# A change to a kernel

A Trainium2 kernel in raw Bass. Each change is traced through the code before it is run; then its result is given, and at the end why.

## The inputs

From the reference program:

~~~python
D_MODEL = 1024
BATCH = 1
SEQ = 256
DEPTH = 2
CHUNK = 64
Q_BLOCK = 128
EPS = 1e-6
ML_HEADS = 4
ML_HD = 256
ML_W = ML_HEADS * ML_HD
ML_CONV = 4
GLA_HEADS = 4
GLA_DK = 64
GLA_DV = 128
GLA_WK = GLA_HEADS * GLA_DK
GLA_W = GLA_HEADS * GLA_DV
GLA_RANK = 16
GLA_TAU = 16.0
DSA_HEADS = 4
DSA_HD = 128
DSA_W = DSA_HEADS * DSA_HD
IDX_HEADS = 8
IDX_DIM = 64
TOPK_MAX = 256
REL_BUCKETS = 32
REL_MAX_DIST = 128
D_MIX = ML_W + GLA_W + DSA_W
COLUMN_LAYOUT = (
    ('ml_q', ML_W), ('ml_k', ML_W), ('ml_v', ML_W), ('ml_o', ML_W), ('ml_z', ML_W),
    ('ml_i', ML_HEADS), ('ml_f', ML_HEADS),
    ('gla_q', GLA_WK), ('gla_k', GLA_WK), ('gla_v', GLA_W), ('gla_a', GLA_RANK), ('gla_r', GLA_W),
    ('dsa_q', DSA_W), ('dsa_k', DSA_W), ('dsa_v', DSA_W), ('dsa_z', DSA_W),
    ('idx_q', IDX_HEADS * IDX_DIM), ('idx_k', IDX_DIM), ('idx_w', IDX_HEADS),
)
N_IN = sum(width for _, width in COLUMN_LAYOUT)
DEPTH_2 = 1
D_FF = 2816
A_HEADS = 8
A_HEAD_DIM = 64
def setup_inputs(seed=0):
    out = dict(first_inputs(seed))
    for name, value in second_inputs(seed + 1).items():
        if name != "x":
            out[name + "_2"] = value
    return out
def setup_inputs(seed=0):
    import zlib
    import numpy as np
    out = dict(_drawn_inputs(seed))
    spreads = {}
    factors = {'ml_conv_b': 6.504,
     'ml_b_i': 64.0,
     'ml_norm_g': 4.247,
     'gla_b_a': 8.0,
     'gla_norm_g': 6.184,
     'dsa_q_g': 8.0,
     'dsa_k_g': 8.0,
     'rel_bias': 3.843,
     'ffn1_norm_2': 3.202,
     'mix_norm_2': 3.166,
     'gmlp_ln_g_2': 8.0,
     'gmlp_ln_b_2': 51.002,
     'gmlp_b_s_2': 4.285,
     'b_gate_2': 8.0,
     'ffn2_norm_2': 3.488}
    for name, (base, spread) in spreads.items():
        noise = np.random.default_rng([zlib.crc32(name.encode()), seed]).standard_normal(out[name].shape)
        drawn = base * np.exp(spread * noise) if base else spread * noise
        out[name] = jnp.asarray(drawn.astype(out[name].dtype))
    for name, factor in factors.items():
        out[name] = (out[name] * factor).astype(out[name].dtype)
    return out
~~~

## The kernel

This version passes the check below. Parts that the changes do not touch are left out, as marked.

~~~python
from contextlib import ExitStack
import numpy as np
import concourse.bass as bass
from concourse import mybir
F32 = mybir.dt.float32
F32R = mybir.dt.float32r
I32 = mybir.dt.int32
ALU = mybir.AluOpType
ACT = mybir.ActivationFunctionType
AX_X = mybir.AxisListType.X
P = 128
D = 1024
T = 256
# ... lines 14 to 18 left out
SLOT = 1024
# ... lines 20 to 72 left out
C_ID, C_ONE, C_TRI = 0, P, 2 * P
# ... lines 74 to 99 left out
def build(nc, d, out):
    ctx = ExitStack()
    with ctx:
# ... lines 103 to 119 left out
        rms = sb("rms", [P, 1024])
        iw = sb("iw", [P, 2, 8])
# ... lines 122 to 137 left out
        gat = sb("gat", [P, 1536])
# ... lines 139 to 150 left out
        rows = mq[:, 6, :]
# ... lines 152 to 159 left out
        gate = gat[:, :].rearrange("p (r t) -> p r t", r=6)
        G_I, G_F, G_E, G_CUM, G_M, G_FM = range(6)
        G_LF, G_A = G_F, G_I
# ... lines 163 to 168 left out
        def branch(k, part):
            return ys[:, k, part, :] if k < 4 else xs[:, k - 4, part, :]
# ... lines 171 to 182 left out
        ps = [ctx.enter_context(nc.psum_tensor(f"ps{b}", [P, 512], F32)) for b in range(8)]
# ... lines 184 to 189 left out
        def xn_ps(k):
            return ps[4 + k // 2][:, k % 2 * T:(k % 2 + 1) * T]
        bias_rows = nc.dram_tensor("bias_rows", [4, P, HOT], F32)
        ident = const[:, C_ID:C_ID + P]
        ones = const[:, C_ONE:C_ONE + P]
# ... lines 195 to 201 stand in the diff
        conv_out conv_e mqk_in ms mp mp_sum mnum num_ev den den_sq hsq hsq_sum hssq hvar hrms
        sum_out x_new ffn_e ffn_h a_ps a_max a_e a_p a_T a_T_ev a_pv a_pv_ev
        at_done m_pads wT_in wT_cut ln_in ge_t ge_e ln_v ln_r vln sg sg_done merged stored""".split()
        S = {n: sem(n) for n in names}
        slot_in = [sem(f"slot_in{s}") for s in range(RAW)]
        lo = [sem(f"lo{s}") for s in range(RAW)]
        x_in = [sem(f"x_in{c}") for c in range(2)]
        def both(r):
            return r.rearrange("p (o t) -> p o t", o=1).broadcast_to((P, 2, T))
        block = ctx.enter_context(nc.Block())
        @block.sync
        def _(sp):
# ... lines 214 to 229 left out
            def load_forget_weights(it):
                if it:
                    sp.wait_ge(S["gl_ps"], it)
# ... lines 233 to 257 left out
            for k in (0, 2, 6, 4):
                if k == 6:
                    sp.wait_ge(S["last_f"], 1)
# ... lines 261 to 265 left out
        def _(pool):
            step = Steps(pool, S["pool_steps"])
            def split(p, reg=0, per=0):
                g = p + RING
                if not on_vector(p):
                    pool.wait_ge(S["hi"], reg * per + (g + 1))
                    for a in range(0, SLOT, SLOT // 2):
                        part = slice(a, a + SLOT // 2)
# ... lines 274 to 293 left out
            for it in range(LAYERS):
                def decay_mask(h):
                    pool.wait_ge(S["dec_e"], it * 4 + h + 1)
                    pool.tensor_tensor(dec[:, h, 0:P], dec[:, h, 0:P], tri, ALU.mult)
                    pool.tensor_tensor(dec[:, h, 2 * P:3 * P], dec[:, h, 2 * P:3 * P], tri,
                                       ALU.mult).then_inc(S["dec_m"], 1)
# ... lines 300 to 309 left out
                jobs = {31: [(decay_mask, 0)], 33: [(decay_mask, 1)], 35: [(decay_mask, 2)],
# ... lines 311 to 341 left out
            pool.wait_ge(S["end_xg"], 8)
            pool.wait_ge(S["end_sb"], 1)
            pool.tensor_tensor(xn[:, KT - 2:KT, :], xn[:, KT - 2:KT, :], both(rms[:, 0:T]), ALU.mult)\
                .then_inc(S["last_f"], 1)
        @block.scalar
        def _(act):
# ... lines 348 to 368 left out
            def squares(n):
                for b in range(4):
                    act.wait_ge(S["x_new"], n * N_UPDATES + (b + 1))
                    act.activation(ps[3][:, :] if b == 0 else sqs[:, b * 512:(b + 1) * 512],
                                   x[:, 2 * b:2 * b + 2, :].rearrange("p a t -> p (a t)"), ACT.Square)\
                        .then_inc(S["sq"], 1)
            def early(n, g, col, ks=range(KT)):
                for k in ks:
# ... lines 377 to 380 left out
                    act.activation(xs[:, k, 0, :], x[:, k, :], ACT.Identity, scale=g[:, col + k:col + k + 1])\
                        .then_inc(S["u_hi"], 1)
            def factor(n):
                inverse_root(n, var_ps, rms[:, 0:T], S["var0"], n + 1, S["rms0"])
            def norm(n, g, col, used):
                for k in range(KT):
                    act.wait_ge(S["x_f"], n * (KT // 2) + (k // 2 + 1))
                    if k < KT - 1:
                        act.wait_ge(S["xs_free"], n * (KT - 1) + (k + 1))
# ... lines 390 to 410 left out
            for it in range(LAYERS):
                act.wait_ge(S["par_in"], it * 16 + 16)
                def row_results():
                    act.wait_ge(S["early"], it * EARLY + 1)
# ... lines 415 to 417 left out
                def early_result(r):
                    act.wait_ge(S["early"], it * EARLY + r + 1)
# ... lines 420 to 455 left out
                def gate_softplus():
                    act.wait_ge(S["gatef"], it + 1)
                    step(act.activation(gate[0:4, G_E, :], gate[0:4, G_E, :], ACT.Exp, scale=-1.0))
                    act.activation(gate[0:4, G_E, :], gate[0:4, G_E, :], ACT.Ln, bias=1.0).then_inc(S["gateln"], 1)
# ... lines 460 to 464 left out
                def forget_gate():
                    act.wait_ge(S["gl_ps"], it + 1)
# ... lines 467 to 481 left out
                def decay_top(h):
                    act.wait_ge(S["rows"], it * 4 + h + 1)
                    act.activation(emr[:, h, :], ps[6 + h % 2][:, T:2 * T], ACT.Exp, scale=-1.0).then_inc(S["emr_in"], 1)
                def decay(h):
                    act.wait_ge(S["dec_d"], it * 4 + h + 1)
                    act.activation(dec[:, h, :], dec[:, h, :], ACT.Exp, scale=-1.0).then_inc(S["dec_e"], 1)
# ... lines 488 to 521 left out
                def rows_hi():
                    act.wait_ge(S["arow"], it * 3 + 3)
# ... lines 524 to 585 left out
                jobs = {8: [(forget_gate,), (index_relu, 0)], 9: [(index_relu, 1)],
# ... lines 587 to 645 left out
            def ffn(at, n, h_done, last):
                def gate_tanh(f):
                    act.wait_ge(S["ffn_t"], h_done + f + 1)
# ... lines 649 to 720 left out
            def branch_hi(k):
                if k < 4:
                    act.wait_ge(S["a_pv_ev"], k + 1)
                else:
                    act.wait_ge(S["sg_done"], k - 3)
                    act.wait_ge(S["xs_free"], (LAYERS + 1) * (KT - 1) + k - 3)
# ... lines 727 to 745 left out
            for r in range(M_EARLY):
                act.wait_ge(S["early"], LAYERS * EARLY + r + 1)
# ... lines 748 to 778 left out
            def end_square(a, b):
                act.wait_ge(S["end_x"], a // 2 + 1 if b - a == 2 else a - 2)
                act.activation(sqs[:, a * T:b * T], x[:, a:b, :].rearrange("p a t -> p (a t)"), ACT.Square)\
                    .then_inc(S["end_sq"], 1)
            def end_gain(k):
                act.activation(xn[:, k, :], x[:, k, :], ACT.Identity, scale=gains2[:, U_FIN + k:U_FIN + k + 1])\
                    .then_inc(S["end_xg"], 1)
# ... lines 786 to 794 left out
            act.wait_ge(S["end_var"], 1)
            step(act.activation(rms[:, 512:514], var[:, 0:2], ACT.Ln))
            act.activation(rms[:, 512:514], rms[:, 512:514], ACT.Exp, scale=-0.5).then_inc(S["end_rms"], 1)
            for k in range(5, 8):
                end_gain(k)
            act.wait_ge(S["end_ps"], 2)
            act.activation(rms[:, 0:T], ps[6][:, 0:T], ACT.Copy).then_inc(S["end_sb"], 1)
        @block.vector
        def _(dve):
            step = Steps(dve, S["dve_steps"])
            tt, ts, stt = dve.tensor_tensor, dve.tensor_scalar, dve.scalar_tensor_tensor
# ... lines 806 to 811 left out
            def mean_square(dst, src, n, done):
                ts(dst, src, 1.0 / n, EPS, ALU.mult, ALU.add).then_inc(done, 1)
            def split(p, reg=0, per=0):
                g = p + RING
                if on_vector(p):
                    dve.wait_ge(S["hi"], reg * per + (g + 1))
                    tt(ring[:, g % RING, 1, :], raw[:, g % RAW, :], ring[:, g % RING, 0, :].bitcast(F32),
                       ALU.subtract).then_inc(lo[g % RAW], 1)
            def early_lo(n, g, col, first=False, ks=range(KT)):
                for k in ks:
                    dve.wait_ge(S["u_hi"], n * KT + (k + 1))
# ... lines 823 to 825 left out
                    stt(xs[:, k, 1, :], x[:, k, :], g[:, col + k:col + k + 1], xs[:, k, 0, :].bitcast(F32),
                        ALU.mult, ALU.subtract).then_inc(S["u_lo"], 1)
            def add_squares(n):
                for b in range(1, 4):
                    dve.wait_ge(S["sq"], n * 4 + b + 1)
# ... lines 831 to 834 left out
                ins.then_inc(S["sq_sum"], 1)
            def factor(n, copy=False):
                dve.wait_ge(S["ssq"], n + 1)
                mean_square(var_ps, ps[4][:, 0:T], D, S["var0"])
                dve.wait_ge(S["rms0"], n + 1)
                v, r = var_ps, rms[:, 0:T]
# ... lines 841 to 845 left out
            def times_factor(dst, bank, scale):
                n = dst.shape[0]
                return stt(dst, ps[bank][0:n, 0:T], -0.5 * scale, rms[0:n, 0:T], ALU.mult, ALU.mult)\
                    .then_inc(S["early"], 1)
# ... lines 850 to 858 left out
            def norm_lo(n, g, col):
                for k in range(KT):
                    dve.wait_ge(S["x_hi"], n * KT + (k // 2 * 2 + 2))
                    stt(xs[:, k, 1, :], xn_ps(k), g[:, col + k:col + k + 1], xs[:, k, 0, :].bitcast(F32),
                        ALU.mult, ALU.subtract).then_inc(S["x_lo"], 1)
            def split_y(src, at, count):
                dve.wait_ge(S["y_hi"], count)
                tt(ys[:, at, 1, :], src, ys[:, at, 0, :].bitcast(F32), ALU.subtract).then_inc(S["y_lo"], 1)
# ... lines 867 to 878 left out
            step(ts(gains[:, V_G:V_MG], par[:, V_G:V_MG], -0.5, None, ALU.mult))
# ... lines 880 to 887 left out
            for it in range(LAYERS):
                def rows_lo():
                    dve.wait_ge(S["rows_hi"], it * 2 + 2)
                    rows2 = gate[0:4, G_M:G_FM + 1, :].rearrange("p r t -> p (r t)")
                    tt(rows_r[32:36, :], rows2, rows_r[0:4, :].bitcast(F32), ALU.subtract).then_inc(S["rows_lo"], 1)
                def mixer_gains():
                    dve.wait_ge(S["par2_in"], 16)
                    ts(gains2[:, 0:U_GAINS], par2[:, 0:U_GAINS], -0.5, None, ALU.mult)
                    step(ts(gains2[:, U_B:U_END], par2[:, U_B:U_END], 0.5, None, ALU.mult))
                def layer_gains():
                    for a, b, by in ((V_MG, V_GG, -0.125), (V_GG, V_DQ, -0.25)):
                        ts(gains[:, a:b], par[:, a:b], by, None, ALU.mult)
# ... lines 900 to 903 left out
                def gate_abs():
                    evacuated(0)
                    stt(gate[0:4, G_E, :], gate[0:4, G_F, :], -1.0, gate[0:4, G_F, :], ALU.mult, ALU.max).then_inc(S["gatef"], 1)
                def gate_scan():
                    dve.wait_ge(S["gateln"], it + 1)
                    step(stt(gate[0:4, G_LF, :], gate[0:4, G_F, :], 0.0, gate[0:4, G_E, :], ALU.min, ALU.subtract))
                    step(dve.tensor_tensor_scan(gate[0:4, G_CUM, :], gate[0:4, G_LF, :], gate[0:4, G_LF, :], 0.0,
                                                ALU.add, ALU.min))
                    tt(gate[0:4, G_A, :], gate[0:4, G_I, :], gate[0:4, G_CUM, :], ALU.subtract).then_inc(S["arow"], 1)
                    dve.wait_ge(S["arow"], it * 3 + 1)
                    dve.tensor_tensor_scan(gate[0:4, G_M, :], gate[0:4, G_A, :], gate[0:4, G_A, :], 0.0,
# ... lines 915 to 920 stand in the diff
                        .then_inc(S["gateT_ev"], 1)
# ... lines 922 to 928 stand in the diff
                    for e in range(2):
                        h = 2 * p + e
                        dve.wait_ge(S["idx_relu"], it * 8 + h + 1)
                        for k, (a, b) in enumerate(((0, P), (P, 3 * P))):
                            src, w = ps[4 + 2 * (p % 2) + e][:, a:b], iw[:, k, h:h + 1]
                            if h == 0:
                                ins = ts(score[:, a:b], src, w, None, ALU.mult)
# ... lines 936 to 942 left out
                def forget_abs():
                    dve.wait_ge(S["gl_x"], it + 1)
                    stt(gs[:, 1, :], gs[:, 0, :], -1.0, gs[:, 0, :], ALU.mult, ALU.max).then_inc(S["gl_abs"], 1)
                def forget_scan():
                    dve.wait_ge(S["gl_ln"], it + 1)
                    step(stt(gs[:, 0, :], gs[:, 0, :], 0.0, gs[:, 1, :], ALU.min, ALU.subtract))
# ... lines 949 to 962 left out
                def penalty():
                    step(ts(score[:], score[:], (BARRED + TAKEN) / 2, -NEG, ALU.is_gt, ALU.mult))
                def decay(h):
                    dve.wait_ge(S["emr_in"], it * 4 + h + 1)
                    ts(dec[:, h, 0:T], ps[6 + h % 2][:, 0:T], aT[:, 0, h:h + 1], 0.0, ALU.subtract, ALU.max)
                    ts(dec[:, h, T:3 * P], ps[6 + h % 2][:, P:T], aT[:, 1, h:h + 1], 0.0, ALU.subtract, ALU.max)\
                        .then_inc(S["dec_d"], 1)
# ... lines 970 to 973 left out
                def dsa_factors(w):
# ... lines 975 to 979 left out
                    if w:
                        k = dtok[:, 2:4, :].rearrange("p a (h n) -> p (a h) n", h=4)
                        tt(k, k, rp.rearrange("p (h o) -> p h o", o=1).broadcast_to((P, 8, P)), ALU.mult)\
                            .then_inc(S["k_scaled"], 1)
                    else:
                        ts(r, rp, 0.5 * float(P) ** -0.5, None, ALU.mult).then_inc(S["q_fac"], 1)
                        dve.wait_ge(S["q_fac"], it + 1)
                def level_distance(lv):
                    n, half = 1 << lv, 1 << (lv - 1)
                    b = gb[:, :, :].rearrange("p c (m n) -> p c m n", n=n)
                    ref = b[:, :, :, half - 1:half].broadcast_to((P, 2, T // n, n))
# ... lines 991 to 993 left out
                    tt(gs[:, 1, :].rearrange("p (c m n) -> p c m n", c=2, n=n), here, ref, ALU.subtract)\
# ... lines 995 to 1052 left out
                def gla_norm(c):
                    dve.wait_ge(S["grms"], it + 1)
                    refine(var[:, c * 512:(c + 1) * 512], rms[:, c * 512:(c + 1) * 512])
                    for h in range(2 * c, 2 * c + 2):
                        ins = stt(y[:, h, :], y[:, h, :], gains[:, V_GG + h:V_GG + h + 1],
                                  rms[:, h * T:(h + 1) * T], ALU.mult, ALU.mult)
# ... lines 1059 to 1080 left out
                def ml_weight(h):
                    dve.wait_ge(S["ms"], it * 4 + h + 1)
                    dve.wait_ge(S["dec_m"], it * 4 + h + 1)
# ... lines 1084 to 1093 left out
                def ml_pair(g):
                    dve.wait_ge(S["hsq"], it * 2 + g + 1)
                    sq = mq[:, 4 * g:4 * g + 4, :].rearrange("p (h c) t -> p h c t", h=2)
                    tt(sq[:, :, 0, :], sq[:, :, 0, :], sq[:, :, 1, :], ALU.add).then_inc(S["hsq_sum"], 1)
# ... lines 1098 to 1102 left out
                def ml_norm(g):
                    dve.wait_ge(S["hrms"], it * 2 + g + 1)
                    refine(var[:, 0:512], rms[:, 0:512])
                    for i in range(4):
                        k = 4 * g + i
                        ins = stt(y[:, 8 + k, :], y[:, 8 + k, :], gains[:, V_MG + k:V_MG + k + 1],
                                  rms[:, i // 2 * T:(i // 2 + 1) * T], ALU.mult, ALU.mult)
                    step(ins)
                def output_gate(r):
# ... lines 1112 to 1118 left out
                        ins = stt(y[:, i, :], up, 1.0, y[:, i, :], ALU.add, ALU.mult)
                    else:
                        i = 4 + r - R_DZ if r < R_GR else r - R_GR if r < R_MO else 8 + r - R_MZ
                        step(stt(up, e, 1.0, ps[r % 4][:, 0:T], ALU.add, ALU.mult))
                        ins = tt(y[:, i, :], y[:, i, :], up, ALU.mult)
# ... lines 1124 to 1130 stand in the diff
                        15: [(decay, 2), (top, 1)], 16: [(decay, 3), (level_distance, 1), (top, 1)],
                        17: [(top, 1), (dsa_mean, 1), (top, 1)], 18: [(dsa_factors, 1)],
                        22: [(dsa_mean, 0), (top, 1)], 23: [(penalty,), (dsa_factors, 0)],
                        24: [(dsa_logit, 0)], 25: [(dsa_logit, 1)], 26: [(dsa_scale, 0)],
                        27: [(dsa_scale, 1), (dsa_logit, 2)], 29: [(dsa_scale, 2)],
# ... lines 1136 to 1142 left out
                if it == LAYERS - 1:
                    jobs[56] = [(mixer_gains,)]
                for lv in range(LEVELS):
                    jobs.setdefault(18 + lv, []).insert(0, (level, lv))
                jobs[18].insert(0, (top, 1))
                def early_result(r):
                    dve.wait_ge(S["slots_used"], it * LAYER_SLOTS + (r + 1))
                    if r == 0:
                        times_factor(rows, 0, 1.0)
# ... lines 1152 to 1171 left out
                for p in range(EARLY, IN_SLOTS):
# ... lines 1173 to 1181 left out
                    for job, *which in jobs.get(p, ()):
# ... lines 1183 to 1185 left out
                step(ts(gains[:, V_G:V_MG], par[:, V_G:V_MG], -0.5, None, ALU.mult))
# ... lines 1187 to 1195 left out
            def ffn(at, n, h_done, y_done, last):
                def gate(f, slot):
                    dve.wait_ge(S["slots_used"], slot + 1)
                    stt(ex[:, 2 + f % 2, :], ps[2 * (f % 2)][:, 0:T], -0.5, rms[:, 0:T], ALU.mult, ALU.mult)\
                        .then_inc(S["ffn_t"], 1)
                def up(f, slot):
                    dve.wait_ge(S["slots_used"], slot + 1)
                    stt(ca[:, f % 2, :], ps[2 * (f % 2) + 1][:, 0:T], -0.5, rms[:, 0:T], ALU.mult, ALU.mult)\
                        .then_inc(S["ffn_u"], 1)
                def up_gate(f):
                    dve.wait_ge(S["ffn_u"], h_done + f + 1)
# ... lines 1207 to 1298 left out
            def spatial(pr):
                dve.wait_ge(S["sg"], pr + 1)
                src = ps[4 + pr][:, 0:T].rearrange("p (c i) -> p c i", c=2)
                b = gat4[:, 0, pr, :].rearrange("p (o i) -> p o i", o=1).broadcast_to((P, 2, P))
# ... lines 1303 to 1305 left out
            def branch_lo(k):
                dve.wait_ge(S["b_hi"], k + 1)
                tt(branch(k, 1), branch_in(k), branch(k, 0).bitcast(F32), ALU.subtract)\
# ... lines 1309 to 1320 left out
            def early_result(r):
                dve.wait_ge(S["slots_used"], MIX_AT + r + 1)
                if r < 4:
                    if r == 0:
                        dve.wait_ge(S["m_pads"], 4)
                    for e in range(2):
                        rows = slice(64 * e, 64 * e + 64)
                        ins = stt(mq[rows, 2 * r + e, :], ps[r][rows, 0:T], -0.5 * 0.125, rms[rows, 0:T],
                                  ALU.mult, ALU.mult)
                    ins.then_inc(S["early"], 1)
# ... lines 1331 to 1366 left out
                if n + YS < KT:
                    split_y(mq[:, n + YS, :], n % YS, y_done + n + YS + 1)
            update_x(3, FFN2_AT, 0.5)
            early_lo(4, par2, U_F2)
            add_squares(4)
            split(FFN2_AT - 1)
            ffn(FFN2_AT, 4, FFN_TILES, y_done + KT, True)
            def end_update(a, b):
                dve.wait_ge(S["end_out"], a // 2 + 1)
                dst = flat(x[:, a:b, :])
                stt(dst, ps[4 + a // 2][:, a % 2 * T:a % 2 * T + (b - a) * T], 0.25, dst, ALU.mult, ALU.add)\
                    .then_inc(S["end_x"], 1)
            def end_fold(a, b, n, squares_done):
                dve.wait_ge(S["end_sq"], squares_done)
                return tt(sqs[:, a * T:(a + n) * T], sqs[:, a * T:(a + n) * T], sqs[:, b * T:(b + n) * T], ALU.add)
            end_update(0, 2)
            end_update(2, 4)
            end_fold(0, 2, 2, 2).then_inc(S["end_fold"], 1)
            end_update(4, 6)
            dve.wait_ge(S["end_fold"], 1)
            end_fold(0, 1, 1, 2).then_inc(S["end_fold"], 1)
            end_fold(4, 5, 1, 3).then_inc(S["end_fold"], 1)
            end_update(6, 7)
            end_update(7, 8)
            dve.wait_ge(S["ssq"], FINAL + 1)
            mean_square(var[:, 0:2], ps[4][:, 0:2], D, S["end_var"])
            dve.wait_ge(S["end_rms"], 1)
            v, r = var[:, 0:2], rms[:, 512:514]
            step(tt(v, v, r, ALU.mult))
            step(tt(v, v, r, ALU.mult))
            stt(r, v, -3.0, r, ALU.add, ALU.mult).then_inc(S["end_r"], 1)
            dve.wait_ge(S["end_ps"], 1)
            for k in range(0, KT - 2, 2):
                dve.wait_ge(S["end_xg"], k + 2)
                tt(xn[:, k:k + 2, :], xn[:, k:k + 2, :], both(ps[5][:, 0:T]), ALU.mult).then_inc(S["x_f"], 1)
        @block.tensor
        def _(pe):
            mm = pe.matmul
            def sum_squares(n):
# ... lines 1406 to 1408 left out
                pe.wait_ge(S["sq_sum"], n + 1)
                for c in range(2):
                    last = mm(ps[4][:, 0:T], ones, sqs[:, c * T:(c + 1) * T], start=(c == 0), stop=(c == 1))
                last.then_inc(S["ssq"], 1)
            PARTS = ((0, 0), (1, 0), (0, 1))
            def tile_product(bank, half, slot, rhs, ks=range(KT), at=0, ready=None, freed=False, first=True, final=True):
# ... lines 1415 to 1417 left out
                for i, (k, wp, xp) in enumerate(order):
                    if ready and wp == 0:
                        ready(k, xp)
                    last = mm(ps[bank][:, half * T:(half + 1) * T],
                              ring[:, slot % RING, wp, (at + k) * P:(at + k + 1) * P], rhs(k, xp),
                              start=(first and i == 0), stop=(final and i == len(order) - 1))
                    if freed and (wp, xp) == PARTS[-1] and k < KT - 1:
                        last.then_inc(S["xs_free"], 1)
# ... lines 1426 to 1430 left out
            def opening():
                def part(slot, wp, xp, k, start=False, stop=False):
                    if slot == 0 and wp == 0:
                        early_ready(0)(k, xp)
                    return mm(ps[slot][:, 0:T], ring[:, slot, wp, k * P:(k + 1) * P], xs_part(k, xp),
                              start=start, stop=stop)
                pe.wait_ge(S["hi"], 1)
                for k in range(4):
                    part(0, 0, 0, k, start=(k == 0))
                for k in range(4):
                    part(0, 0, 1, k)
                part(0, 0, 0, 4)
                pe.wait_ge(lo[0], 1)
                for k in range(3):
                    part(0, 1, 0, k)
                    part(0, 0, 0, 5 + k)
                for k in range(3, KT):
                    part(0, 1, 0, k)
                for k in range(4, KT):
                    last = part(0, 0, 1, k, stop=(k == KT - 1))
# ... lines 1451 to 1453 left out
                for xp in range(2):
                    for k in range(KT):
                        part(1, 0, xp, k, start=(k == 0 and xp == 0))
                pe.wait_ge(lo[1], 1)
                for k in range(KT):
                    last = part(1, 1, 0, k, stop=(k == KT - 1))
                last.then_inc(S["slots_used"], 1)
            def first_two(a, b, rhs, ready):
                def part(bank, slot, k, wp, xp, start=False, stop=False):
                    return mm(ps[bank][:, 0:T], ring[:, slot % RING, wp, k * P:(k + 1) * P], rhs(k, xp),
                              start=start, stop=stop)
# ... lines 1465 to 1480 left out
            def value_slot(banks, slot, q, by_tile=False):
                for tt in range(2):
                    for k in range(2):
                        for j, (wp, xp) in enumerate(PARTS):
# ... lines 1485 to 1487 left out
                            last = mm(ps[banks[tt]][:, :].rearrange("p (j c) -> p j c", j=4),
# ... lines 1489 to 1491 left out
            def sum_slot_lo_last(slot, at, y_lo):
                for parts in (PARTS[0:2], PARTS[2:3]):
                    for n in range(KT):
                        if parts[0][1] == 1 and n == 0:
                            pe.wait_ge(S["y_lo"], y_lo)
                        for wp, xp in parts:
                            ins = mm(ps[4 + n // 2][:, n % 2 * T:(n % 2 + 1) * T],
# ... lines 1499 to 1501 left out
            def sum_slot(slot, at, first, last_one):
                for n in range(KT):
                    for j, (wp, xp) in enumerate(PARTS):
                        ins = mm(ps[4 + n // 2][:, n % 2 * T:(n % 2 + 1) * T],
# ... lines 1506 to 1511 left out
            def early_ready(n):
                def ready(k, part):
                    if part == 0:
                        pe.wait_ge(S["u_hi"], n * KT + (k + 1))
                    else:
                        pe.wait_ge(S["u_lo"], n * KT + (k + 1))
                return ready
            def norm_ready(n):
                def ready(k, part):
                    if part == 0:
                        pe.wait_ge(S["x_hi"], n * KT + (k + 1))
                    else:
                        pe.wait_ge(S["x_lo"], n * KT + (k + 1))
                return ready
            def xs_part(k, part):
                return xs[:, k, part, :]
            def bias_product():
                pe.wait_ge(S["bias_r"], 2)
                for h in range(4):
                    mm(ps[4 + h][:, 0:HOT], rb_r[:, h:h + 1].broadcast_to((64, P)), hot_r,
                       start=True, stop=True).then_inc(S["bias_ps"], 1)
            def keep_awake(count):
                zeros = ke[:, :, :, :].rearrange("p b a t -> p (b a t)")
                pe.wait_ge(S["pads"], 1)
                for _ in range(count):
                    mm(ps[7][:, :], zeros[:, 0:P], zeros[:, 0:512], start=True, stop=True)
            keep_awake(AWAKE)
            for it in range(LAYERS):
# ... lines 1540 to 1543 left out
                def bank_free(r):
# ... lines 1545 to 1548 left out
                    elif r - 4 >= EARLY:
                        evacuated(r - 4)
                    elif r >= 4:
                        pe.wait_ge(S["early"], it * EARLY + r - 4 + 1)
                def index_columns():
                    evacuated(0)
# ... lines 1555 to 1569 stand in the diff
                        pe.wait_ge(S["gateT_ev"], it + 1)
                        pe.wait_ge(S["pick_in"], 1)
                        pe.wait_ge(S["rows_lo"], it + 1)
                        pe.wait_ge(S["idx_used"], it * 4 + 4)
                    elif h > 1:
                        pe.wait_ge(S["emr_in"], it * 4 + h - 1)
                        pe.wait_ge(S["dec_d"], it * 4 + h - 1)
                    mm(ps[6 + h % 2][:, :], pick[:, h, :], rows_r, start=True, stop=True).then_inc(S["rows"], 1)
                def index_logits(p):
                    evacuated(R_IQ + 3)
                    if p == 0:
                        pe.wait_ge(S["x_hi"], it * KT + 4)
                        pe.wait_ge(S["x_lo"], it * KT + 4)
                    elif p == 1:
                        pe.wait_ge(S["x_hi"], (it + 1) * KT)
                        pe.wait_ge(S["x_lo"], (it + 1) * KT)
# ... lines 1586 to 1589 left out
                    for e, rows in enumerate(halves):
                        mm(two[e][:, 0:P], iq[rows, p, 0:P], ik[rows, 0:P], start=True, stop=True)
                    for e, rows in enumerate(halves):
                        mm(two[e][:, P:3 * P], iq[rows, p, P:T], ik[rows, :],
                           start=True, stop=True).then_inc(S["idx_ps"], 1)
                def forget_gate():
                    pe.wait_ge(S["wa_in"], 16 * it + 16)
                    pe.wait_ge(S["early"], it * EARLY + 6)
                    for c in range(2):
                        last = mm(ps[1][:, c * T:(c + 1) * T], wa[:, c * P:(c + 1) * P], rows, start=True, stop=True)
                    last.then_inc(S["gl_ps"], 1)
                def dsa_across(w, c):
# ... lines 1602 to 1609 left out
                    for e in range(2):
                        for tt in range(2):
                            h = 2 * c + e
                            last = pe.transpose(ps[4][:, (2 * e + tt) * P:(2 * e + tt + 1) * P],
                                                dtok[:, 2 * w + tt, h * P:(h + 1) * P], ident)
                    last.then_inc(S["tokT"], 1)
                def level(lv):
# ... lines 1617 to 1620 left out
                    else:
                        evacuated(R_GK + 1)
                        pe.wait_ge(S["gl_x"], it + 1)
                        pe.wait_ge(S["dec_d"], it * 4 + 4)
                        pe.wait_ge(S["emr_in"], it * 4 + 4)
                    for tt in range(2) if lv < LEVELS else (0,):
                        for pr in range(2):
# ... lines 1628 to 1633 left out
                            for e in range(2):
                                rows = slice(64 * e, 64 * e + 64)
                                last = mm(second(ps[6 + e][:, (2 * tt + pr) * P:(2 * tt + pr + 1) * P]),
                                          kk[rows, keys], second(qq[rows, queries]), start=True, stop=True)
# ... lines 1638 to 1656 left out
                def dsa_logits(u):
# ... lines 1658 to 1663 left out
                    heads, n, ts = (range(4), P, slice(0, P)) if u == 0 else \
# ... lines 1665 to 1723 left out
                def ml_squares(g):
# ... lines 1725 to 1727 left out
                    sq = mq[:, 4 * g:4 * g + 4, :].rearrange("p (h c) t -> p h c t", h=2)
# ... lines 1729 to 1731 left out
                jobs = {7: [(index_columns,), (forget_gate,)],
# ... lines 1733 to 1743 left out
                for lv in range(LEVELS + 1):
                    jobs.setdefault(18 + lv, []).insert(0, (level, lv))
                for p in range(IN_SLOTS):
                    done = results_at(p)
                    if p in VALUE_SLOTS:
# ... lines 1749 to 1752 left out
                        if q == 0 and r == R_DK:
                            pe.wait_ge(S["iwT_ev"], it + 1)
                            pe.wait_ge(S["gl_x"], it + 1)
                        arrived(p)
                        if r == EARLY:
                            pe.wait_ge(S["x_hi"], it * KT + 2 * q + 2)
                            pe.wait_ge(S["x_lo"], it * KT + 2 * q + 2)
# ... lines 1760 to 1778 left out
                    for job, *which in jobs.get(p, ()):
# ... lines 1780 to 1787 left out
            def end_sums(slot, y_done):
                first = FFN_TILES - 3
                def part(n, tiles):
                    for i in tiles:
                        for j, (wp, xp) in enumerate(PARTS):
                            ins = mm(ps[4 + n // 2][:, n % 2 * T:(n % 2 + 1) * T],
                                     ring[:, (slot + i) % RING, wp, n * P:(n + 1) * P], ys[:, (first + i) % YS, xp, :],
                                     start=False, stop=(i == 2 and j == 2), skip_group_check=True)
                    return ins
                here(slot + 1)
                pe.wait_ge(S["y_lo"], y_done + first + 2)
                for n in range(4):
                    part(n, (0, 1))
                here(slot + 2)
                pe.wait_ge(S["y_lo"], y_done + first + 3)
                for n in range(4):
                    ins = part(n, (2,))
                    if n % 2:
                        ins.then_inc(S["end_out"], 1)
                part(4, (0, 1, 2))
                part(5, (0, 1, 2)).then_inc(S["end_out"], 1)
                part(6, (0, 1, 2))
                part(7, (0, 1, 2)).then_inc(S["end_out"], 1)
            def ffn(at, n, h_done, y_done, last=False):
                here(at)
                here(at + 1)
                first_two((0, at), (1, at + 1), xs_part, early_ready(n))
                here(at + 2)
                around_squares(2, at + 2, n)
                here(at + 3)
                tile_product(3, 0, at + 3, xs_part).then_inc(S["slots_used"], 1)
                for f in range(2, FFN_TILES):
                    slot = at + 4 + 3 * (f - 2)
                    if f == 2:
                        pe.wait_ge(S["ffn_t"], h_done + 1)
# ... lines 1823 to 1827 left out
                    if f == 2:
                        pe.wait_ge(S["ffn_u"], h_done + 1)
# ... lines 1830 to 1846 left out
            def scores2(h):
# ... lines 1848 to 1852 left out
                mm(ps[4 + h % 2][:, 0:P], mq[:, h, 0:P], dqk[:, 4 + h // 2, 0:P], start=True, stop=True)
                mm(ps[4 + h % 2][:, P:3 * P], mq[:, h, P:T], dqk[:, 4 + h // 2, :],
                   start=True, stop=True).then_inc(S["a_ps"], 1)
            def turn2(h):
# ... lines 1857 to 1859 left out
                for q in range(3):
                    last = pe.transpose(ps[7][:, q * P:(q + 1) * P],
                                        lg[:, h % 2, q * P:(q + 1) * P], ident)
                last.then_inc(S["a_T"], 1)
            def values2(h):
# ... lines 1865 to 1870 left out
                mm(o, mix_values(0, h), pml[:, h % 2, 0:T], start=(h % 2 == 0), stop=False)
                mm(o[:, P:T], mix_values(1, h), pml[:, h % 2, T:3 * P], start=False, stop=(h % 2 == 1))\
# ... lines 1873 to 1895 left out
            def m_bank_free(r):
                if r - 4 >= M_EARLY:
                    m_evac(r - 4)
                elif r >= 4:
                    pe.wait_ge(S["early"], LAYERS * EARLY + r - 4 + 1)
            for p in range(MIX_IN_SLOTS + GATE_SLOTS):
                slot = MIX_AT + p
                if 8 <= p < 16:
# ... lines 1904 to 1908 left out
                    if r == M_EARLY:
                        pe.wait_ge(S["x_hi"], LAYERS * KT + 2 * q + 2)
                        pe.wait_ge(S["x_lo"], LAYERS * KT + 2 * q + 2)
# ... lines 1912 to 1928 left out
            for n in range(KT):
# ... lines 1930 to 1935 left out
                for g in range(2):
                    last = tile_product(n % 4, g, slot, lambda k, part: branch(4 * g + k, part), range(4), at=4 * g,
                                        ready=(lambda k, part: pe.wait_ge(
                                            S["b_lo" if part else "b_hi"], 4 * g + k + 1)) if n == 0 else None)
# ... lines 1940 to 1951 left out
            def end_squares(k, first=False, final=False):
                for c in range(2):
                    last = mm(ps[4][:, c:c + 1], sqs[:, k * T + c * P:k * T + (c + 1) * P], ones[:, 0:1],
                              start=(first and c == 0), stop=(final and c == 1), skip_group_check=True)
                return last
            pe.wait_ge(S["end_fold"], 3)
            end_squares(0, first=True)
            end_squares(4)
            pe.wait_ge(S["end_sq"], 4)
            end_squares(6)
            pe.wait_ge(S["end_sq"], 5)
            end_squares(7, final=True).then_inc(S["ssq"], 1)
# ... lines 1964 to 1971 stand in the diff
    n = np.abs(rel)
    large = exact + (np.log(np.maximum(n, 1).astype(np.float32) / np.float32(exact))
                     / np.float32(np.log(128 / exact)) * np.float32(half - exact)).astype(np.int32)
    return np.where(rel > 0, half, 0) + np.where(n < exact, n, np.minimum(large, half - 1))
def constants():
# ... lines 1977 to 1999 left out
def layer_weights(w, wo):
    names = ("mq", 1024), ("mk", 1024), ("mv", 1024), ("mo", 1024), ("mz", 1024), ("i", 4), ("f", 4), \
        ("gq", 256), ("gk", 256), ("gv", 512), ("ga", 16), ("gr", 512), ("dq", 512), ("dk", 512), \
        ("dv", 512), ("dz", 512), ("iq", 512), ("ik", 64), ("iw", 8)
# ... lines 2004 to 2007 left out
    rows = np.zeros((D, P), np.float32)
    rows[:, 0:4], rows[:, 32:36], rows[:, 64:80], rows[:, 96:104] = c["i"], c["f"], c["ga"], c["iw"]
    t, v = in_tiles, value_tiles
    return [t(rows), t(np.concatenate([c["ik"], c["ik"]], 1)), t(c["iq"]), t(c["dq"]), t(c["dk"]), t(c["gq"]),
            t(c["gk"]), v(c["gv"]), v(c["dv"]), t(c["mq"]), t(c["mk"]), v(c["mv"]), t(c["gr"]), t(c["dz"]),
            t(c["mo"]), t(c["mz"]), row_tiles(np.concatenate([wo[1024:], wo[:1024]], 0))]
def ffn_weights(gate, up, down):
    g, u, o = in_tiles(gate), in_tiles(up), row_tiles(down)
# ... lines 2016 to 2067 left out
~~~

## The check

Each version is built for the chip and then run in the instruction-level simulator with its race detector on. The run must end, and the outputs must be finite and agree with the reference within bounds. A version can fail by a data race, a semaphore race, a deadlock, NaN or inf, wrong values, a read of memory that it has not written, or a refusal by the build. The simulator fills memory that was never written with NaN and refuses most reads of bytes that still belong to an earlier tile.

## Change 1, to the kernel above

~~~diff
--- before.py
+++ after.py
@@ -195,7 +195,7 @@
         tri = const[:, C_TRI:C_TRI + P]
         names = """g_in const_in par_in par2_in rb_in bias_ps bias_sb bias_out bias_in pads hi y_hi y_lo x_f x_hi b_hi b_lo rest_in tap
         dve_steps act_steps pool_steps slots_used evac gated
-        sq ssq var0 rms0 end_out end_x end_sq end_fold end_var end_rms end_r end_ps end_xg end_sb u_hi u_lo early xs_free sq_sum last_f ffn_t ffn_u x_lo gatef gateln arow gateT gateT_ev iwT iwT_ev rows dec_d dec_e dec_m emr_in
+        sq ssq var0 rms0 end_out end_x end_sq end_fold end_var end_rms end_r end_ps end_xg end_sb u_hi u_lo early xs_free sq_sum last_f ffn_t ffn_u x_lo gatef gateln arow acol gateT gateT_ev iwT iwT_ev rows dec_d dec_e dec_m emr_in
         gl_ps gl_x gl_abs gl_ln gl_cum lev_d lev_e lev_q lev_k lev_ps lev_ev levx_ev
         gout gout_ev gsq gssq gvar grms idx_ps idx_relu idx_used
         dsq dvar drms k_scaled q_fac tokT dqk_in rows_hi rows_lo bias_r pick_in wa_in dl_ps dl dl_max dl_e dl_p dT dT_ev dpv dpv_ev
@@ -915,6 +915,10 @@
                                            ALU.max, ALU.max).then_inc(S["arow"], 1)
                     dve.wait_ge(S["arow"], it * 3 + 2)
                     tt(gate[0:4, G_FM, :], gate[0:4, G_CUM, :], gate[0:4, G_M, :], ALU.add).then_inc(S["arow"], 1)
+                def gate_in_rows():
+                    dve.wait_ge(S["gl_ps"], it + 1)
+                    dve.wait_ge(S["iwT"], it + 1)
+                    dve.tensor_copy(rows[0:4, :], gate[0:4, G_A, :]).then_inc(S["acol"], 1)
                 def gate_columns():
                     dve.wait_ge(S["gateT"], it + 1)
                     dve.tensor_copy(aT[:, :, :], ps[4][:, 384:392].rearrange("p (t h) -> p t h", t=2))\
@@ -922,7 +926,7 @@
                     dve.wait_ge(S["gateT_ev"], it + 1)
                 def index_columns():
                     dve.wait_ge(S["iwT"], it + 1)
-                    ts(iw[:, :, :], ps[0][:, 0:16].rearrange("p (t h) -> p t h", t=2), 8.0 ** -0.5, None,
+                    ts(iw[:, :, :], ps[0][:, 0:T].rearrange("p (t c) -> p t c", t=2)[:, :, 96:104], 8.0 ** -0.5, None,
                        ALU.mult).then_inc(S["iwT_ev"], 1)
                     dve.wait_ge(S["iwT_ev"], it + 1)
                 def index_sum(p):
@@ -1124,7 +1128,7 @@
                     ins.then_inc(S["gated"], 1)
                 def y_tile(i):
                     split_y(y[:, i, :], i % YS, it * OUT_SLOTS + (i + 1))
-                jobs = {8: [(index_columns,), (index_sum, 0)], 9: [(forget_abs,), (index_sum, 1)],
+                jobs = {8: [(index_columns,), (index_sum, 0)], 9: [(gate_in_rows,), (forget_abs,), (index_sum, 1)],
                         10: [(rows_lo,), (index_sum, 2)],
                         11: [(gate_columns,), (index_sum, 3), (bar,)], 12: [(forget_scan,), (layer_gains,)],
                         13: [(decay, 0), (top, 1)], 14: [(decay, 1), (top, 1)],
@@ -1555,15 +1559,14 @@
                     pe.wait_ge(S["rest_in"], 16)
                     pe.wait_ge(S["early"], it * EARLY + 5)
                     for tt in range(2):
-                        last = mm(ps[0][:, 8 * tt:8 * tt + 8], rows[:, tt * P:(tt + 1) * P], ident[:, 96:104],
-                                  start=True, stop=True)
+                        last = pe.transpose(ps[0][:, tt * P:(tt + 1) * P], rows[:, tt * P:(tt + 1) * P], ident)
                     last.then_inc(S["iwT"], 1)
                 def gate_columns():
-                    pe.wait_ge(S["arow"], it * 3 + 1)
+                    pe.wait_ge(S["acol"], it + 1)
                     pe.wait_ge(S["idx_used"], it * 4 + 1)
                     for tt in range(2):
-                        last = mm(ps[4][:, 384 + 4 * tt:388 + 4 * tt], gate[0:4, G_A, tt * P:(tt + 1) * P],
-                                  ident[0:4, 0:4], start=True, stop=True)
+                        last = mm(ps[4][:, 384 + 4 * tt:388 + 4 * tt], rows[:, tt * P:(tt + 1) * P],
+                                  ident[:, 0:4], start=True, stop=True)
                     last.then_inc(S["gateT"], 1)
                 def spread_rows(h):
                     if h == 0:
@@ -1964,8 +1967,7 @@
             pe.wait_ge(S["end_r"], 1)
             for b in (5, 6):
                 for c in range(2):
-                    last = mm(ps[b][:, c * P:(c + 1) * P], rms[:, 512 + c:513 + c].broadcast_to((P, P)), ident,
-                              start=True, stop=True)
+                    last = pe.transpose(ps[b][:, c * P:(c + 1) * P], rms[:, 512 + c:513 + c].broadcast_to((P, P)), ident)
                 last.then_inc(S["end_ps"], 1)
 def bucket(rel):
     half, exact = 16, 8
~~~

### Trace

1. The hunks.
 - (a) Adds semaphore name `acol`.
 - (b) Adds DVE `gate_in_rows`: waits `gl_ps` and `iwT`, copies `gate[0:4, G_A, :]` into `rows[0:4, :]` (part of `mq[:, 6, :]`), increments `acol`.
 - (c) DVE `index_columns` reads `ps[0][:, 0:T]` as (t c), columns 96:104 of each half, instead of columns 0:16.
 - (d) DVE job 9 now begins with `gate_in_rows`.
 - (e) PE `index_columns` does two transposes into `ps[0]` 0:128 and 128:256 instead of two 8-column matmuls.
 - (f) PE `gate_columns` waits `acol` instead of `arow`, with stationary `rows` (K=128) and moving `ident[:, 0:4]`, still into `ps[4]` 384:392.
 - (g) At the end, two broadcast matmuls per bank 5 and 6 become transposes.

2. Hunk (a). The nine lines of names hold 19, 6, 35, 12, 9, 21, 15, 12 and 14, which is 143, so 144 now. `slot_in` and `lo` add 2·RAW and `x_in` adds 2. RAW is not printed, but each raw slot is a [P, 1024] buffer, so it is likely small; of the 256 semaphores on the core some are reserved. `acol` has one incrementer, once per layer, and one waiter at `it + 1`, so no different increment can meet that wait.

3. Hunk (b), the source. Has `gate[0:4, G_A]` landed when the copy reads it? G_A is row 0. `gate_scan` writes it with `.then_inc(S["arow"], 1)` and then itself runs `dve.wait_ge(S["arow"], it * 3 + 1)`. A DVE instruction after `gate_scan` is therefore past that completion, which matters because the Trainium skill's VectorE page says the drain alone does not make a same-engine read-after-write safe. Is `gate_scan` issued before job 9? `rows_lo` in job 10 waits `rows_hi`, which waits `arow` at `it*3+3`, and the printed entries for jobs 8 to 12 do not contain `gate_scan`. It therefore stands earlier on the queue; its exact call line is left out.

4. Hunk (b), the destination. Who still reads `rows[0:4]` when it is overwritten?
 - PE `index_columns` reads all of `rows`; `iwT` on its last transpose is waited for.
 - PE `forget_gate` reads `rows` as moving operand; `gl_ps` on its last matmul is waited for.
 - ACT `row_results` waits `early` at `it*EARLY+1` and makes the gate rows. `gate_abs` calls `evacuated(0)` before it reads G_F, so DVE is already past ACT's reads; the body of that ACT job is left out.
 - DVE's own earlier write, `times_factor(rows, 0, 1.0)`, increments `early`. PE waited for it before `iwT`, so the two writes are ordered.
 
 All known readers are covered.

5. Does `gate_in_rows` stall DVE for ever? `gl_ps` comes from PE job 7, `7: [(index_columns,), (forget_gate,)]`, which needs `wa_in` and `early` at `it*EARLY+6`, both produced before job 8. Moreover `forget_abs`, next in job 9, waits `gl_x`, and ACT makes that after `gl_ps`. `iwT` was already awaited by DVE in job 8. The new waits demand nothing that DVE did not already demand in job 9.

6. Can PE `gate_columns` now wait on something behind it? It needs `acol` from DVE job 9. Formerly its latest need was `idx_used` at `it*4+1`, released by `index_sum(0)` in DVE job 8, so the dependence moves one slot later. DVE at p=9 may first split a weight slot whose `hi` depends on PE freeing slot 9. If PE runs `gate_columns` after slot 9 or 10, slot 9 is already done and `gate_in_rows` stands first among the jobs. If PE ran it after slot 8, a cycle could form. The PE entry is among the left-out job lines. The printed consumers are DVE `gate_columns` in job 11 and `spread_rows(0)`, which needs `gateT_ev`. Nothing printed puts it as early as slot 8, so no cycle is shown.

7. Hunk (f), values. Stationary `rows[:, tt*P:(tt+1)*P]` is [128, 128] and moving `ident[:, 0:4]` is [128, 4]. The output [128, 4] picks partitions 0 to 3, which now hold G_A. The other 124 partitions are multiplied by zero, which is harmless only if they are finite. `times_factor` with `n = dst.shape[0]` wrote all 128 partitions from a full-bank product whose unused weight columns are zeros (`rows = np.zeros((D, P))`). So `aT` gets the same numbers. For tt=0 the columns are 384:388, for tt=1 388:392, matching DVE's read.

8. Hunk (f), waits dropped. `arow` ordered PE after G_A; `acol` follows it on DVE and on the copy itself. Bank 4 is still guarded by `idx_used`. Who overwrites `rows` after the PE read? DVE waits `gateT` in job 11, before its later `mq` work. The `mq` weights come after `gv` and `dv` in the slot order, so any other writer of projection results follows later PE products, and the skill's TensorE page states that matmuls complete in program order. The next layer's `times_factor` is behind DVE's `gateT` wait.

9. Hunks (c) and (e): bank 0 now takes columns 0:256. The wait on `early` at `it*EARLY+5` covers result r=4, the last occupant of bank 0, read by `times_factor` at 0:T. The next occupant: `if q == 0 and r == R_DK: pe.wait_ge(S["iwT_ev"], it + 1)`. With rows 0, ik 1, iq 2 to 5 and dq in two token halves (`dtok[:, 2 * w + tt, ...]`), R_DK would be 8, bank 0. The wider area is inside the same bank, so the same wait protects it. Both transposes finish before `iwT`, and DVE then reads, so there is no bank conflict.

10. Contents for DVE. Token tile t occupies columns t·128 to t·128+127, and column c is row c. Slice 96:104 is the idx weight rows (`rows[:, 96:104] = c["iw"]`). The view is [128, 2, 8], equal to `iw`. The PSUM read is fp32 with one PSUM input, legal for VectorE.

11. Transpose legality in (e) and (g). The skill's PSUM page says transposes write the input dtype uncast; `ps` is F32, and the existing `pe.transpose(ps[7]..., lg..., ident)` has the same form. The pairing hazard there concerns 1- and 2-byte elements only. In (g) the input is `rms[:, 512+c:513+c].broadcast_to((P, P))`: out[i, j] = in[j, i] = rms[j], the same as the old product. The zero step lies in the free dimension, dim 0 still steps one row, and the old matmul used that broadcast as its stationary operand. Bits cleared by a transpose matter to no open accumulation: `end_r` follows the last `ssq`, and banks 5 and 6 were read by `end_update` before. The increment stays on the last instruction of each bank, so `end_ps` still reaches 1 and 2.

12. Name scope. `rows` in `gate_in_rows` and PE `gate_columns` is the outer view; the `rows = slice(...)` assignments are inside other functions, and `times_factor(rows, ...)` and `forget_gate` already use the outer name in each block.

13. Weighing. The riskiest new access is the overwrite of `rows[0:4]`; it is closed by the `gl_ps` and `iwT` waits. The remaining doubts are the unseen slot of PE `gate_columns` and the broadcast input of the final transpose. No printed line shows a fault, so the forecast is a pass.

Verdict before the run: it passes the check (chance of passing: 80 in 100).

### Result

The version passed the check. It also gave the right result on a Trainium2 chip.

## Why change 1 passed

A near version failed with a data race:

~~~text
RaceCondition: Single-core race (core 0)
READ(gat) without proper synchronization with prior op WRITE(gat) which is DVE instruction #44, but this READ is only synchronized with DVE instructions through #43.
Prior Instruction I-4549 : DVE TensorTensor wait:S[dve_steps]>=8 out=[dt.float32@gat_set:[[1536, 4], [1, 256]]] in=[dt.float32@gat_set:[[1536, 4], [1, 256]], dt.float32@gat_set+768:[[1536, 4], [1, 256]]] op=AluOpType.subtract 
Current Instruction I-4552 : DVE TensorTensor wait:S[iwT]>=1 out=[dt.float32@mq_set+1536:[[2048, 4], [1, 256]]] in=[dt.float32@gat_set:[[1536, 4], [1, 256]], dt.float32@gat_set+768:[[1536, 4], [1, 256]]] op=AluOpType.subtract  update:S[arow]++1
~~~

From that version to this one (the hunks that bear on the fault; 6 others are left out):

~~~diff
--- before.py
+++ after.py
@@ -910,8 +910,5 @@
                     step(dve.tensor_tensor_scan(gate[0:4, G_CUM, :], gate[0:4, G_LF, :], gate[0:4, G_LF, :], 0.0,
                                                 ALU.add, ALU.min))
-                    tt(gate[0:4, G_A, :], gate[0:4, G_I, :], gate[0:4, G_CUM, :], ALU.subtract)
-                    dve.wait_ge(S["gl_ps"], it + 1)
-                    dve.wait_ge(S["iwT"], it + 1)
-                    tt(rows[0:4, :], gate[0:4, G_I, :], gate[0:4, G_CUM, :], ALU.subtract).then_inc(S["arow"], 1)
+                    tt(gate[0:4, G_A, :], gate[0:4, G_I, :], gate[0:4, G_CUM, :], ALU.subtract).then_inc(S["arow"], 1)
                     dve.wait_ge(S["arow"], it * 3 + 1)
                     dve.tensor_tensor_scan(gate[0:4, G_M, :], gate[0:4, G_A, :], gate[0:4, G_A, :], 0.0,
@@ -919,4 +916,8 @@
                     dve.wait_ge(S["arow"], it * 3 + 2)
                     tt(gate[0:4, G_FM, :], gate[0:4, G_CUM, :], gate[0:4, G_M, :], ALU.add).then_inc(S["arow"], 1)
+                def gate_in_rows():
+                    dve.wait_ge(S["gl_ps"], it + 1)
+                    dve.wait_ge(S["iwT"], it + 1)
+                    dve.tensor_copy(rows[0:4, :], gate[0:4, G_A, :]).then_inc(S["acol"], 1)
                 def gate_columns():
                     dve.wait_ge(S["gateT"], it + 1)
~~~

The place that could most easily break is the source of `gate_in_rows`: `dve.tensor_copy(rows[0:4, :], gate[0:4, G_A, :])` reads what an earlier instruction of the same engine wrote. Two lines in `gate_scan` keep it right. The subtraction into `gate[0:4, G_A, :]` carries `.then_inc(S["arow"], 1)`, and DVE then runs `dve.wait_ge(S["arow"], it * 3 + 1)`, so every later DVE read comes after completion.

The near version lacked both between writer and reader. Its first `tt` had no increment; the waits before the second were `gl_ps` and `iwT`, which PE increments. The message names the pair: I-4549 (DVE #44) writes `gat_set` at offset 0, and I-4552 reads offset 0 into `mq_set+1536`, which is `rows`, while synchronized only through #43. The message shows the missing synchronization, and the VectorE page has the rule: the DRAIN after every DVE op does not make a same-engine read-after-write safe.

Since `G_LF, G_A = G_F, G_I`, that second subtraction also read a row already overwritten, so even when ordered it would have subtracted `G_CUM` twice (not run). Copying `G_A` removes this too.

The destination is safe because `gl_ps` and `iwT` follow PE's last earlier reads of `rows`, and `acol` holds PE's `gate_columns` until the copy lands.

The trace in hindsight. The forecast was right. Step 3 decided it: it asked whether `G_A` had landed and closed the question with the `arow` wait that the near version lacked before its read. Step 4 closed the overwrite with `gl_ps` and `iwT`. One detail is false: step 7's "full-bank product" is `ps[bank][0:n, 0:T]`, 256 of the bank's 512 columns; the conclusion about 128 finite partitions stands. The count in step 2, 143 names and then 144, recounts correctly. Step 6 left PE's slot for `gate_columns` open, and step 13 left the broadcast transpose open; the pass and the right chip result settle both for this version. The place of the `gate_scan` call, the later writers of `mq` in step 8 and `R_DK` as 8 in step 9 rested on left-out lines.

To carry over. When a change adds a VectorE read of a row that VectorE has just written, find the increment on that write or on a later VectorE compute instruction and the VectorE wait that covers it before the read (on it directly, or on a later increment of another engine that had waited for it), or an explicit drain between them, and check whether the row's name aliases an input that was overwritten in place.
